# A change to a kernel

A Trainium2 kernel in raw Bass. Each change is traced through the code before it is run; then its result is given, and at the end why.

## The inputs

From the reference program:

~~~python
D_MODEL = 1024
BATCH = 1
SEQ = 512
DEPTH = 2
CTX_LEN = 256
GRID_W = 64
N_BRANCH = 4
BRANCH_WIDTH = 256
RET_HEADS = 4
RET_DK = 64
RET_DV = 64
RET_CHUNK = 128
RET_THETA = 10000.0
GLA_HEADS = 4
GLA_DK = 64
GLA_DV = 64
GLA_RANK = 16
GLA_TAU = 16.0
GLA_CHUNK = 64
GQA_HEADS = 4
GQA_KV_HEADS = 2
GQA_DH = 64
DIFF_HEADS = 4
DIFF_DQK = 32
DIFF_DV = 64
Q_BLOCK = 128
ROPE_THETA = 10000.0
D_FF = 2816
CONV_W = 3
RMS_EPS = 1e-6
IN_WIDTH = sum(w for _, w in IN_SPLITS)
kernel_name = 'hybrid_parallel_ret_gla_gqa_diff_convffn'
_drawn_inputs = setup_inputs
def setup_inputs(seed: int = 0) -> dict:
    key = jax.random.key(seed)
    ks = iter(jax.random.split(key, 32))
    def nrm(shape, s):
        return jax.random.normal(next(ks), shape, jnp.float32) * s
    L = DEPTH
    ret_logit = jnp.log(2.0 ** (5.0 + jnp.arange(RET_HEADS, dtype=jnp.float32)) - 1.0)
    return {
        'x': nrm((BATCH, SEQ, D_MODEL), 1.0),
        'c': nrm((BATCH, D_MODEL), 1.0),
        'ctx': nrm((BATCH, CTX_LEN, D_MODEL), 1.0),
        'c_ctx': nrm((D_MODEL,), 1.0),
        'w_mod': nrm((L, D_MODEL, 6 * D_MODEL), 0.5 * D_MODEL ** -0.5),
        'b_mod': nrm((L, 6 * D_MODEL), 0.02),
        'norm1': 1.0 + nrm((L, D_MODEL), 0.02),
        'norm2': 1.0 + nrm((L, D_MODEL), 0.02),
        'w_in': nrm((L, D_MODEL, IN_WIDTH), D_MODEL ** -0.5),
        'ret_decay': ret_logit[None, None, :] + nrm((L, 2, RET_HEADS), 0.1),
        'gla_gate_up': nrm((L, 2, GLA_RANK, GLA_HEADS * GLA_DK), GLA_RANK ** -0.5),
        'gla_gate_b': nrm((L, 2, GLA_HEADS * GLA_DK), 0.1),
        'gla_norm': 1.0 + nrm((L, GLA_DV), 0.02),
        'gqa_qnorm': 1.0 + nrm((L, GQA_DH), 0.02),
        'gqa_knorm': 1.0 + nrm((L, GQA_DH), 0.02),
        'dif_qnorm': 1.0 + nrm((L, DIFF_DQK), 0.02),
        'dif_knorm': 1.0 + nrm((L, DIFF_DQK), 0.02),
        'dif_lambda': nrm((L, 4, DIFF_DQK), 0.1),
        'dif_subln': 1.0 + nrm((L, DIFF_DV), 0.02),
        'w_branch': nrm((L, N_BRANCH, BRANCH_WIDTH, D_MODEL), BRANCH_WIDTH ** -0.5),
        'w_out': nrm((L, D_MODEL, D_MODEL), D_MODEL ** -0.5),
        'w_up': nrm((L, D_MODEL, 2 * D_FF), D_MODEL ** -0.5),
        'conv_w': nrm((L, CONV_W, D_FF), CONV_W ** -0.5),
        'conv_b': nrm((L, D_FF), 0.02),
        'w_down': nrm((L, D_FF, D_MODEL), D_FF ** -0.5),
    }
def setup_inputs(seed=0):
    import zlib
    import numpy as np
    out = dict(_drawn_inputs(seed))
    spreads = {}
    factors = {'norm1': 6.057,
     'norm2': 6.457,
     'gla_gate_b': 7.786,
     'gla_norm': 8.0,
     'gqa_qnorm': 8.0,
     'gqa_knorm': 8.0,
     'dif_qnorm': 8.0,
     'dif_knorm': 8.0,
     'dif_lambda': 8.0,
     'dif_subln': 8.0,
     'conv_b': 8.0}
    for name, (base, spread) in spreads.items():
        noise = np.random.default_rng([zlib.crc32(name.encode()), seed]).standard_normal(out[name].shape)
        drawn = base * np.exp(spread * noise) if base else spread * noise
        out[name] = jnp.asarray(drawn.astype(out[name].dtype))
    for name, factor in factors.items():
        out[name] = (out[name] * factor).astype(out[name].dtype)
    return out
~~~

## The kernel

This version passes the check below. Parts that the changes do not touch are left out, as marked.

~~~python
import math
from contextlib import ExitStack
import numpy as np
import concourse.bass as bass
import concourse.mybir as mybir
from concourse.alu_op_type import AluOpType as ALU
F32 = mybir.dt.float32
F32R = mybir.dt.float32r
U8 = mybir.dt.uint8
ACT = mybir.ActivationFunctionType
AX = mybir.AxisListType.X
P = 128
D = 1024
KT = D // P
LAT, CTX = 512, 256
T = LAT + CTX
TL, TC = LAT // P, CTX // P
NT = TL + TC
DEPTH = 2
GRID_W = 64
DFF = 2816
FT = DFF // P
MODT = 6 * D // P
RANK = 16
EPS = 1e-6
GATES = 3360
RING = 4
# ... lines 28 to 33 stand in the diff
    "gla": dict(n=1, feat=[1024, 1152, 1280, 1408, 2048], nq=2, tok=[1536, 1664, 1792, 1920]),
    "gqa": dict(n=2, feat=[2080, 2208, 2336], nq=2, tok=[2464]),
    "dif": dict(n=3, feat=[2592, 2720, 2848, 2976], nq=2, tok=[3104, 3232]),
}
BEFORE = {"gla": "ret", "gqa": "gla", "dif": "gqa"}
VA_BMOD, VA_N1, VA_N2, VA_CB, VA_ROWS = 0, MODT, MODT + KT, MODT + 2 * KT, MODT + 2 * KT + FT
VB_CW, VB_C, VB_QN, VB_ROWS = 0, 3 * FT, 3 * FT + 2 * KT, 3 * FT + 2 * KT + 4
SMALL = [("ident", P), ("ones", P), ("sum64", P), ("sum32", P), ("perm64", P), ("perm32", P),
         ("tri", 2 * P), ("rest", 2 * P), ("two", P), ("swap", P)]
def constants():
# ... lines 44 to 50 left out
    for d in (64, 32):
        c[f"sum{d}"] = (j // d == i // d).astype(f) / d
        half = d // 2
        first = i % d < half
# ... lines 55 to 76 left out
class Tally:
    def __init__(self):
        self.count, self.at = {}, {}
    def add(self, sem, key, by=1):
        self.count[sem] = self.count.get(sem, 0) + by
        self.at[key] = (sem, self.count[sem], 0)
    def loop(self, keys, iters, by=1):
        per = {}
        for sem, key in keys:
            per[sem] = per.get(sem, 0) + by
        seen = {}
        for sem, key in keys:
            seen[sem] = seen.get(sem, 0) + by
            self.at[key] = (sem, self.count.get(sem, 0) + seen[sem], per[sem])
        for sem, n in per.items():
            self.count[sem] = self.count.get(sem, 0) + n * iters
class Chain:
    def __init__(self, eng, sem):
        self.eng, self.sem, self.n, self.it = eng, sem, 0, None
    def __call__(self, ins):
        ins.then_inc(self.sem, 1)
# ... lines 98 to 102 left out
    def enter(self, i, per):
        self.it, self.start = (i, per), self.n
    def leave(self, iters):
        i, per = self.it
        assert self.n - self.start == per, (self.n - self.start, per)
        self.n, self.it = self.start + per * iters, None
def schedule(depth=DEPTH):
    ev = Tally()
    chunk, fill, fills = {}, {}, [0] * 4
# ... lines 112 to 114 left out
    def split_chunks(keys, iters):
        for n, key in enumerate(keys):
            splits[key] = keys[n - 1]
        ev.loop([("split_ready", ("split", key, j)) for key in keys for j in range(2)], iters)
        ev.loop([("half_used", ("half", key)) for key in keys], iters)
    def chunks(keys, iters=1):
        for n, key in enumerate(keys):
            chunk[key] = (nch[0] + n, len(keys) if iters > 1 else 0)
        nch[0] += len(keys) * iters
    def take(key, p, ready=None, iters=1, per=0):
        fill[key] = (p, fills[p], per, ready)
        fills[p] += 1
        if ready is None:
            ev.add(f"full{p}", ("full", key))
    for l in range(depth):
# ... lines 130 to 141 left out
        for which in (1, 2):
            if which == 2:
# ... lines 144 to 215 left out
                keys = [("g", l, u, b) for u in range(4) for b in range(5)]
# ... lines 217 to 242 left out
        keys = []
        for u in range(4):
            keys += [("up", l, u)] + ([("mod", l + 1, m) for m in BEHIND_UP[u]] if l + 1 < depth else [])
        chunks(keys, FT // 2)
        for k in range(KT):
            ev.add("stream_split", ("hsplit", l, 2, k))
        split_chunks([("up", l, u) for u in range(4)], FT // 2)
        base = list(fills)
        for u in range(4):
            take(("up", l, u), u, "chunk")
# ... lines 253 to 262 stand in the diff
        ev.add("final_ready", ("fr", t))
    return ev, chunk, fill, splits
def between_projections(l):
    keys = [(kind[0], l, b, n) for b in ("ret", "gla", "gqa", "dif") for kind in ("feat", "tok")
            for n in range(len(BR[b][kind]))]
    left = list(range(MOD0, MODT)) if l == 0 else []
    extra = len(left) - len(keys)
    return {key: [left.pop(0) for _ in range(2 if n < extra else 1)] for n, key in enumerate(keys) if left}
def close(fill, fills, base, iters, keys):
    per = [a - b for a, b in zip(fills, base)]
    for key in keys:
# ... lines 274 to 277 left out
def bass_hybrid_backbone(nc, A, out):
    ev, chunk, fill, splits = schedule()
    ctx = ExitStack()
    with ctx:
        def sb(name, shape, dt=F32):
            return ctx.enter_context(nc.sbuf_tensor(name, shape, dt))
        xT = sb("xT", [P, KT, T])
# ... lines 285 to 299 left out
        modv = sb("modv", [P, MODT, 2])
        arena_at = nc.sbuf_base
        arena = sb("arena", [P, (FT + 2 + KT) * T])
        w_hi = sb("w_hi", [P, 2, KT // 2, P], F32R)
        w_lo = sb("w_lo", [P, 2, KT // 2, P], F32R)
        one = sb("one", [P, 1])
# ... lines 306 to 322 left out
        S = {}
        for name in (["consts", "ident_in", "vectors_in", "x_in", "out_done", "chunk_done", "dve", "act", "pool"]
# ... lines 325 to 327 left out
            S[name] = ctx.enter_context(nc.semaphore(name))
        def at(key, i=0):
            sem, n, per = ev.at[key]
            return S[sem], n + per * i if per else n
        def sem(key):
            return S[ev.at[key][0]]
        def chunk_no(key, i=0):
            n, per = chunk[key]
            return n, (n + per * i if per else n)
        def slot(key):
            return ring[:, chunk[key][0] % RING]
        def half_free(key, j, i):
            other, before = splits[key], i if splits[key] != last_split(key) else i - 1
# ... lines 341 to 346 left out
        def landed(key, i=0):
            n, per = chunk[key]
            return S[f"landed{n % RING}"], 16 * (n // RING + 1) + (16 * (per // RING) * i if per else 0)
        def room(key, i=0):
            p, n, per, _ = fill[key]
            assert n > 0
            return S[f"freed{p}"], n + per * i if per else n
        def filled(key, i=0, ck=None):
            ready = fill[key][3]
            if ready is None:
                return at(("full", key), i)
            if ready == "chunk":
                return S["chunk_done"], chunk_no(ck or key, i)[1] + 1
            return at(ready, i)
        def emptied(key, i=0):
            p, n, per, _ = fill[key]
            return S[f"freed{p}"], n + 1 + (per * i if per else 0)
        def psum(key):
            return pair[fill[key][0]]
        def freed(key):
            return S[f"freed{fill[key][0]}"]
        def fullsem(key):
            return S[f"full{fill[key][0]}"]
        def segs(w):
            return [(0, min(w, LAT))] + ([(LAT, w)] if w > LAT else [])
# ... lines 372 to 389 left out
        W = {l: (T if l < last else LAT) for l in range(DEPTH)}
        NQ = {l: W[l] // P for l in range(DEPTH)}
# ... lines 392 to 413 left out
        G = {}
# ... lines 415 to 431 left out
        ff = arena[:, 0:FT * T].rearrange("p (c t) -> p c t", t=T)
        conv = arena[:, FT * T:(FT + 2) * T].rearrange("p (c t) -> p c t", t=T)
        rests = nc.alloc_sbuf_tensor_at("rests", [P, KT, T], F32R, offset=hT_at)
        lead = {1: nc.alloc_sbuf_tensor_at("lead1", [P, KT, T], F32R, offset=arena_at),
# ... lines 436 to 461 left out
        def _(sp):
            def load(key, src, i=None, k=KT, w=P, ahead=0):
                n, now = chunk_no(key, 0 if i is None else i)
                if n >= RING or i is not None:
                    if ahead >= 0:
                        sp.wait_ge(S["chunk_done"], now - RING + 1 + ahead)
                sp.dma_start(slot(key)[:, 0:k, 0:w], src).then_inc(S[f"landed{n % RING}"], 16)
# ... lines 469 to 473 left out
            for l in range(DEPTH):
# ... lines 475 to 495 left out
                with sp.Fori(0, 2) as i:
                    for u in range(4):
                        for b in range(4):
                            load(("g", l, u, b), wg[bass.ds(4 * i + u + KT * b, 1)].squeeze(0), i, ahead=b // 3)
                        load(("g", l, u, 4), wb[bass.ds(4 * i + u, 1)].squeeze(0), i, ahead=-1)
                wo = A["w_out"][l].rearrange("(k p) (c n) -> c p k n", p=P, n=P)
                with sp.Fori(0, 2) as i:
                    for u in range(4):
                        load(("out", l, u), wo[bass.ds(4 * i + u, 1)].squeeze(0), i)
                wu = A["w_up"][l].rearrange("(k p) (s c n) -> s c p k n", p=P, s=2, n=P)
                if l < last:
                    wn = A["w_mod"][l + 1].rearrange("(k p) (c n) -> c p k n", p=P, n=P)
                with sp.Fori(0, FT // 2) as i:
                    for u in range(4):
                        load(("up", l, u), wu[u % 2, bass.ds(2 * i + u // 2, 1)].squeeze(0), i)
                        for m in (BEHIND_UP[u] if l < last else ()):
# ... lines 512 to 521 stand in the diff
            def projection(key, rhs, width, i=0, M=P, kt=KT, first=False):
                pe.wait_ge(*room(key, i))
                acc = psum(key)
                pe.wait_ge(*landed(key, i))
                for a, b in segs(width):
                    for k in range(kt):
                        if first:
                            pe.wait_ge(*at(("h", key[1], 1, k)))
                        mm = pe.matmul(acc[0:M, a:b], slot(key)[:, k, 0:M], rhs[:, k, a:b], start=k == 0, stop=k == kt - 1)
                mm.then_inc(S["chunk_done"], 1)
            def split_projection(key, which, width, i):
                pe.wait_ge(*room(key, i))
                acc = psum(key)
                for j in range(2):
                    if key in (("g", key[1], 0, 0), ("up", key[1], 0)):
                        pe.wait_ge(*at(("hsplit", key[1], which, KT // 2 * (j + 1) - 1)))
                    pe.wait_ge(*at(("split", key, j), i))
                    for a, b in segs(width):
                        for k in range(KT // 2):
                            n = KT // 2 * j + k
                            pe.matmul(acc[:, a:b], w_hi[:, j, k], lead[which][:, n, a:b], start=n == 0, stop=False)
# ... lines 543 to 548 stand in the diff
                pe.wait_ge(*landed(key))
                for t in range(tiles):
                    for k in range(KT):
                        mm = pe.matmul(acc[:, t * P:(t + 1) * P], hT[:, k, t * P:(t + 1) * P], slot(key)[:, k],
                                       start=k == 0, stop=k == KT - 1)
                mm.then_inc(S["chunk_done"], 1)
            def modulation(key, col, i=0):
                pe.wait_ge(*landed(key, i))
                for k in range(KT):
                    mm = pe.matmul(pair[3][:, col], slot(key)[:, k], cs[:, :, k], start=k == 0, stop=k == KT - 1)
                mm.then_inc(S["chunk_done"], 1)
            def norm(l, which):
                pe.wait_ge(*room(("norm", l, which)))
# ... lines 562 to 567 left out
            def mean_squares(l, b, n):
                pe.wait_ge(*room(("qkn", l, b, n)))
# ... lines 570 to 574 left out
            def rotate(l, b, n):
                pe.wait_ge(*room(("rope", l, b, n)))
# ... lines 577 to 583 left out
            def retention(l):
                b = "ret"
                def step(now, before):
                    if now:
                        t, h = now
                        pe.wait_ge(*room(("s", l, b, t, h)))
# ... lines 590 to 609 left out
            def values_ready(l, b, t, h):
                if h == 0:
                    pe.wait_ge(*room(("o", l, b, t)))
# ... lines 613 to 622 left out
            def softmax(l, b):
                maps = 2 if b == "dif" else 1
                def scores(t, h):
                    for m in range(maps):
                        pe.wait_ge(*room(("s", l, b, t, h, m)))
                        acc = psum(("s", l, b, t, h, m))
                        if b == "dif":
                            lo, n, qi, ki = 64 * (h % 2) + 32 * m, 32, h // 2, 2 + h // 2
                        else:
                            lo, n, qi, ki = 64 * (h % 2), 64, h // 2, 2 if h // 2 == h % 2 else 3
# ... lines 633 to 636 left out
                def step(now, before):
                    if before:
                        values_ready(l, b, *before)
                    if now:
                        t, h = now
                        pe.wait_ge(*room(("pt", l, b, t, h)))
# ... lines 643 to 671 left out
            def gla(l):
# ... lines 673 to 681 left out
                def update(t):
                    pe.wait_ge(*room(("U", l, t)))
# ... lines 684 to 691 left out
                for t in range(NT):
                    la = G["la"][t // 2][:, 512 * (t % 2):512 * (t % 2) + 512]
                    pe.wait_ge(*room(("cum", l, t)))
                    acc = psum(("cum", l, t))
                    pe.wait_ge(*at(("la", l, t // 2)))
                    for d in range(2):
                        for c in range(2):
                            lo = d * 256 + c * P
# ... lines 700 to 702 left out
                    pe.wait_ge(*room(("rest", l, t)))
# ... lines 704 to 710 left out
                    pe.wait_ge(*room(("ktok", l, t)))
# ... lines 712 to 716 left out
                def diagonal(t):
                    ts = slice(t * P, (t + 1) * P)
                    pe.wait_ge(*room(("diag", l, t)))
                    acc = psum(("diag", l, t))
                    for h in range(4):
                        pb = 64 * (h % 2)
                        lo = 512 * (h % 2) + P * (h // 2)
# ... lines 724 to 727 left out
                for t in range(NQ[l]):
                    for n in range(len(LEVELS)):
                        pe.wait_ge(*room(("lev", l, t, n)))
                        acc = psum(("lev", l, t, n))
                        pe.wait_ge(*at(("qk", l, t, n)))
                        for h in range(4):
                            pb = 64 * (h % 2)
                            lo = 512 * (h % 2) + P * (h // 2)
# ... lines 736 to 740 left out
                    pe.wait_ge(*room(("o", l, "gla", t)))
                    acc = psum(("o", l, "gla", t))
                    pe.wait_ge(*emptied(("lev", l, t, len(LEVELS) - 1)))
                    for c in range(2):
                        for part in range(3):
                            for s in range(2):
                                pb, lo = 64 * s, 512 * s + 64 * c
# ... lines 748 to 754 left out
            def turn_outputs(l, b):
# ... lines 756 to 759 left out
                for c in range(2):
                    pe.wait_ge(*room(("y", l, b, c)))
# ... lines 762 to 767 left out
            for k in range(KT):
                if k >= 4:
                    pe.wait_ge(*room(("x", k)))
# ... lines 771 to 776 left out
            for i in range(2 * DEPTH):
                pe.wait_ge(*room(("vec", i)))
# ... lines 779 to 781 left out
            pe.wait_ge(S["set0"], 1)
            for l in range(DEPTH):
                if l == 0:
                    pe.wait_ge(*emptied(("vec", 3)))
                    with pe.Fori(0, MOD0 // 4) as i:
# ... lines 787 to 793 stand in the diff
                def behind(key):
                    for m in between.get(key, []):
                        modulation(("modx", l, m), slice(MODCOL + 2 * m, MODCOL + 2 * m + 2))
                norm(l, 1)
                for b in ("ret", "gla", "gqa", "dif"):
                    nf, nt = len(BR[b]["feat"]), len(BR[b]["tok"])
                    lag = 4 if b == "ret" else 2
                    for j in range(nf + lag):
                        if j < nf:
                            projection(("f", l, b, j), hT, W[l] if is_q(b, j) else T, M=32 if BR[b]["feat"][j] == 2048 else P,
                                       first=b == "ret" and j == 0)
# ... lines 805 to 833 left out
                with pe.Fori(0, 2) as i:
                    for u in range(4):
                        for b in range(4):
                            split_projection(("g", l, u, b), 1, W[l], i)
                        pe.wait_ge(*landed(("g", l, u, 4), i))
                        for b in range(4):
                            pe.wait_ge(*room(("yb", l, u, b), i))
# ... lines 841 to 845 left out
                            mm.then_inc(fullsem(("yb", l, u, b)) if b < 3 else S["chunk_done"], 1)
                pe.wait_ge(*at(("merged", l, 3), 1))
                with pe.Fori(0, 2) as i:
                    for u in range(4):
                        projection(("out", l, u), mT, W[l], i)
                norm(l, 2)
                with pe.Fori(0, FT // 2) as i:
                    for u in range(4):
                        split_projection(("up", l, u), 2, W[l], i)
                        for m in (BEHIND_UP[u] if l < last else ()):
                            pe.wait_ge(*room(("up", l, 3), i))
# ... lines 857 to 873 stand in the diff
                acc = psum(("final", t))
                for k in range(KT):
                    mm = pe.transpose(acc[:, k * P:(k + 1) * P], xT[:, k, t * P:(t + 1) * P], ident)
                mm.then_inc(fullsem(("final", t)), 1)
        @block.gpsimd
        def _(pool):
            link = Chain(pool, S["pool"])
            for dst, src in loads[N_HW:]:
# ... lines 882 to 894 stand in the diff
                pool.wait_ge(*emptied(("U", l, NT - 1)))
                order = [(t, n) for t in range(NQ[l]) for n in range(len(LEVELS))]
                for m, (t, n) in enumerate(order):
                    if m >= 2:
                        pool.wait_ge(*at(("qk", l, *order[m - 2])))
                    h = LEVELS[n]
                    side = [G["dd"][(len(LEVELS) * t + n) % 2][:, s].rearrange("p c (n s h) -> p c n s h", s=2, h=h) for s in range(2)]
                    for d in range(2):
                        bb = bT[:, 2 * d:2 * d + 2, t * P:(t + 1) * P].rearrange("p c (n s h) -> p c n s h", s=2, h=h)
                        border = bb[:, :, :, 0, h - 1:h] if d == 0 else bb[:, :, :, 1, 0:1]
                        ref = border.to_broadcast([P, 2, P // (2 * h), h])
                        pool.tensor_tensor(side[0][:, :, :, 1 - d], bb[:, :, :, 1 - d], ref, ALU.subtract)
                        ins = pool.tensor_tensor(side[1][:, :, :, d], ref, bb[:, :, :, d], ALU.subtract)
                    ins.then_inc(sem(("dd", l, t, n)), 1)
            for l in range(DEPTH):
                gla_exponents(l)
                with pool.Fori(0, 2) as i:
                    link.enter(i, 4 * 4 * 2)
                    for u in range(4):
                        for b in range(4):
                            split(("g", l, u, b), i)
                    link.leave(2)
                with pool.Fori(0, FT // 2) as i:
                    link.enter(i, 4 * 2)
# ... lines 919 to 924 stand in the diff
            for dst, src in loads[4:N_HW]:
                act.dma_start(dst, src).then_inc(S["consts"], 16)
            act.wait_ge(S["set7"], 1)
            for dst, src in late_loads:
                act.dma_start(dst, src).then_inc(S["consts"], 16)
            for k in range(KT):
                act.wait_ge(*filled(("x", k)))
                acc = psum(("x", k))
                act.activation(xT[:, k], acc[:, 0:T], ACT.Copy).then_inc(freed(("x", k)), 1)
# ... lines 934 to 939 left out
            def norm(l, which):
                w = W[l] if which == 2 else T
                act.wait_ge(*filled(("norm", l, which)))
                acc = psum(("norm", l, which))
                act.activation(rs[:, 0:w], acc[:, 0:w], ACT.Sqrt, bias=eps).then_inc(freed(("norm", l, which)), 1)
                act.wait_ge(*at(("modr", l, 0 if l == 0 and which == 1 else 1)))
                for k in range(KT):
                    act.wait_ge(*at(("scaled", l, which, k)))
                    for s, (x, y) in enumerate(segs(w)):
                        ins = act.activation(hT[:, k, x:y], tb[:, k % 2, x:y], ACT.Identity,
                                             scale=a1[:, which - 1, k, s:s + 1],
                                             bias=modv[:, 24 * (which - 1) + k, s:s + 1])
                    ins.then_inc(sem(("h", l, which, k)), 1)
            def out_of_psum(dst, key, w, scale=1.0):
                act.wait_ge(*filled(key))
                acc = psum(key)
                act.activation(dst, acc[0:dst.shape[0], 0:w], ACT.Copy, scale=scale).then_inc(freed(key), 1)
# ... lines 957 to 959 left out
            def root(l, b, n):
                w = W[l] if is_q(b, n) else T
                act.wait_ge(*filled(("qkn", l, b, n)))
                acc = psum(("qkn", l, b, n))
                act.activation(prep[:, 1, 0:w], acc[:, 0:w], ACT.Sqrt, bias=eps).then_inc(freed(("qkn", l, b, n)), 1)
            def softmax(l, b):
# ... lines 966 to 968 left out
                def transposed(n):
                    t, h = order[n]
                    lo = 0 if t < TL else LAT
                    if n >= 2:
                        act.wait_ge(*at(("pv", l, b, *order[n - 2])))
                    act.wait_ge(*filled(("pt", l, b, t, h)))
                    acc = psum(("pt", l, b, t, h))
                    act.activation(pt_s[:, h % 2, lo:T], acc[:, lo:T], ACT.Copy).then_inc(freed(("pt", l, b, t, h)), 1)
                for n, (t, h) in enumerate(order):
                    lo = 0 if t < TL else LAT
                    if n >= 2:
                        act.wait_ge(*filled(("pt", l, b, *order[n - 2])))
                    for m in range(maps):
# ... lines 982 to 984 left out
                        act.activation(prob[:, h % 2, m, lo:T], pair[fill[key][0]][:, lo:T], ACT.Exp, scale=scale,
                                       bias=nmx[:, c:c + 1],
                                       accum_out=rsum[t % 2][:, 4 * m + h:4 * m + h + 1]).then_inc(freed(key), 1)
# ... lines 988 to 991 left out
            def gla(l):
# ... lines 993 to 997 left out
                for t in range(NT):
                    ts = slice(t * P, (t + 1) * P)
                    act.wait_ge(*filled(("cum", l, t)))
# ... lines 1001 to 1004 left out
                    act.activation(el[:, 2:4, t:t + 1], cum[:, 2:4, 0:1], ACT.Exp).then_inc(freed(("cum", l, t)), 1)
                    if t >= 2:
                        act.wait_ge(*emptied(("ktok", l, t - 2)))
                    act.wait_ge(*filled(("rest", l, t)))
                    acc = psum(("rest", l, t))
                    act.activation(G["ex"][t % 2], acc[:, 0:512], ACT.Exp).then_inc(freed(("rest", l, t)), 1)
# ... lines 1011 to 1018 left out
            for l in range(DEPTH):
                norm(l, 1)
                for b in ("ret", "gla", "gqa", "dif"):
                    nf, nt = len(BR[b]["feat"]), len(BR[b]["tok"])
                    for j in range(nf + nt):
# ... lines 1024 to 1027 left out
                        else:
                            n = j - nf
                            tiles = NQ[l] if n >= 2 else NT
# ... lines 1031 to 1087 left out
        def _(dve):
# ... lines 1089 to 1114 left out
            def modulation(l, part, first, end):
# ... lines 1116 to 1121 left out
                for w in range(2):
                    if first <= 24 * w + 8 < end:
                        nv = vec[:, 2 * l, VA_N1 + KT * w:VA_N1 + KT * (w + 1)].unsqueeze(2).to_broadcast([P, KT, 2])
                        ins = dve.scalar_tensor_tensor(out=a1[:, w], in0=modv[:, 24 * w + 8:24 * w + 16], scalar=1.0, in1=nv,
# ... lines 1126 to 1152 left out
            def split_stream(l, which, k):
                w = W[l]
                hi, h = lead[which][:, k, 0:w], hT[:, k, 0:w]
# ... lines 1156 to 1158 left out
            def prep_tiles(l, b):
                cos_sin = {"ret": 0, "gqa": 2, "dif": 4}[b]
                tiles = len(BR[b]["feat"])
# ... lines 1162 to 1239 left out
            def softmax(l, b):
# ... lines 1241 to 1243 left out
                def maxima(n):
                    t, h = order[n]
                    lo = 0 if t < TL else LAT
# ... lines 1247 to 1263 left out
                def differ(n):
                    t, h = order[n]
                    lo = 0 if t < TL else LAT
# ... lines 1267 to 1276 left out
                def transposed(n):
                    t, h = order[n]
                    lo = 0 if t < TL else LAT
# ... lines 1280 to 1300 left out
            def gla(l):
                for n in range(len(BR["gla"]["feat"])):
                    dve.wait_ge(*emptied(("f", l, "gla", n)))
                for g in range(NT // 2):
# ... lines 1305 to 1307 left out
                    dve.tensor_tensor(lx.rearrange("p (t n) -> p t n", t=2), acc[:].rearrange("p (t n) -> p t n", t=2),
                                      gate_b[:, l].unsqueeze(1).to_broadcast([P, 2, 512]), ALU.add).then_inc(freed(("logit", l, g)), 1)
                    dve.wait_ge(*emptied(("logit", l, g)))
                    dve.scalar_tensor_tensor(out=la, in0=lx, scalar=-1.0, in1=lx, op0=ALU.mult, op1=ALU.min).then_inc(
                        sem(("abs", l, g)), 1)
                    dve.wait_ge(*at(("abs", l, g)))
                for g in range(NT // 2):
                    dve.wait_ge(*at(("ln", l, g)))
                    dve.scalar_tensor_tensor(out=G["la"][g], in0=G["lx"][g], scalar=0.0, in1=G["la"][g], op0=ALU.min,
                                             op1=ALU.subtract).then_inc(sem(("la", l, g)), 1)
                    dve.wait_ge(*at(("la", l, g)))
                def take_update(t):
                    dve.wait_ge(*filled(("U", l, t)))
# ... lines 1321 to 1323 left out
                    dve.tensor_copy(G["U"][64:128, t], blocks[64:128, :, 64:128]).then_inc(freed(("U", l, t)), 1)
                    dve.wait_ge(*emptied(("U", l, t)))
                for t in range(NT):
                    if t >= 2:
                        take_update(t - 2)
                    dve.wait_ge(*filled(("ktok", l, t)))
                    acc = psum(("ktok", l, t))
                    dve.wait_ge(*emptied(("rest", l, t)))
                    for d in range(2):
                        ins = dve.tensor_tensor(G["kd"][t % 2][:, 256 * d:256 * d + 256], acc[:, 0:256],
                                                G["ex"][t % 2][:, 256 * d:256 * d + 256], ALU.mult)
                    ins.then_inc(freed(("ktok", l, t)), 1)
# ... lines 1336 to 1343 left out
                def state_step(s):
                    for d in range(2):
                        cur, nxt = orders[d][s], orders[d][s + 1]
                        for c in (2 * d, 2 * d + 1):
                            ins = dve.scalar_tensor_tensor(out=G["S"][:, nxt, c], in0=G["S"][:, cur, c],
# ... lines 1349 to 1351 left out
                def weighted(t, n):
                    ts = slice(t * P, (t + 1) * P)
                    dve.wait_ge(*at(("e", l, t, n)))
                    if n >= 2:
                        dve.wait_ge(*filled(("lev", l, t, n - 2)))
                    e = G["dd"][(len(LEVELS) * t + n) % 2]
                    dve.tensor_tensor(G["ql"][n % 2], q[:, 0:2, ts], e[:, 0], ALU.mult)
                    dve.tensor_tensor(G["kl"][n % 2], q[:, 2:4, ts], e[:, 1], ALU.mult).then_inc(sem(("qk", l, t, n)), 1)
                    dve.wait_ge(*at(("qk", l, t, n)))
                weighted(0, 0)
                for t in range(NQ[l]):
                    ts = slice(t * P, (t + 1) * P)
                    qt = q[:, 0:2, ts].unsqueeze(1).to_broadcast([P, 2, 2, P])
                    def select(n):
                        dve.wait_ge(*filled(("lev", l, t, n)))
# ... lines 1367 to 1373 left out
                    dve.wait_ge(*filled(("diag", l, t)))
                    acc = psum(("diag", l, t))
                    dve.tensor_tensor(G["pt"], acc[:].rearrange("p (s c t) -> p s c t", s=2, t=P)[:, :, 0:2],
                                      K["two"].unsqueeze(1).unsqueeze(1).to_broadcast([P, 2, 2, P]), ALU.mult).then_inc(freed(("diag", l, t)), 1)
# ... lines 1378 to 1389 left out
            def finish(l, b):
# ... lines 1391 to 1400 left out
                ins = dve.tensor_tensor(o4, o4, oss[:, 0:4 * nq].unsqueeze(2).to_broadcast([P, 4 * nq, 64]), ALU.mult)
                if b != "ret":
                    link(ins)
                    ins = dve.tensor_tensor(o4, o4, onorm[:, 0 if b == "gla" else 1, l].unsqueeze(1).to_broadcast([P, 4 * nq, 64]),
                                            ALU.mult)
                if b != "dif":
                    link(ins)
                    dve.wait_ge(*at(("osilu", l, b)))
                    oc = o_sb[:, 0:nq].rearrange("p t (c n) -> p c t n", c=2)
# ... lines 1410 to 1422 stand in the diff
                            ins = dve.scalar_tensor_tensor(out=xs, in0=acc[:, x:y],
                                                           scalar=modv[:, bass.ds(g0 + 4 * i + u, 1), s], in1=xs,
                                                           op0=ALU.mult, op1=ALU.add)
                        ins.then_inc(freed(key), 1)
                        dve.wait_ge(*emptied(key, i))
                for u in range(4):
                    dve.wait_ge(*emptied((kind, l, u), 1))
            for l in range(DEPTH):
# ... lines 1431 to 1451 left out
                with dve.Fori(0, 2) as i:
                    link.enter(i, per)
                    for u in range(4):
                        m = mT[:, bass.ds(4 * i + u, 1), 0:w].squeeze(1)
                        for b in range(4):
                            key = ("yb", l, u, b)
                            dve.wait_ge(*emptied(("g", l, u, b), i))
                            dve.wait_ge(*filled(key, i, ck=("g", l, u, 4)))
                            acc = psum(key)
                            if b == 0:
                                dve.tensor_tensor(m, acc[:, 0:w], sig[:, b, 0:w], ALU.mult).then_inc(freed(key), 1)
                                dve.wait_ge(*emptied(key, i))
                            else:
                                dve.tensor_tensor(prod[:, 0:w], acc[:, 0:w], sig[:, b, 0:w], ALU.mult).then_inc(freed(key), 1)
                                dve.wait_ge(*emptied(key, i))
                                ins = dve.tensor_tensor(m, m, prod[:, 0:w], ALU.add)
                                if b < 3:
                                    link(ins)
                                else:
                                    ins.then_inc(sem(("merged", l, u)), 1)
# ... lines 1472 to 1476 left out
                with dve.Fori(0, FT // 2) as i:
                    link.enter(i, 2 * len(segs(w)))
                    for u in range(2):
                        dve.wait_ge(*filled(("up", l, 2 * u), i))
# ... lines 1481 to 1483 left out
                        for x, y in segs(w):
                            left = dve.scalar_tensor_tensor(out=cu[:, x + 1:y], in0=acc[:, x:y - 1],
                                                            scalar=cw[:, bass.ds(2 * i + u, 1)], in1=cu[:, x + 1:y],
                                                            op0=ALU.mult, op1=ALU.add)
                            link(left)
                        for x, y in segs(w):
                            right = dve.scalar_tensor_tensor(out=cu[:, x:y - 1], in0=acc[:, x + 1:y],
                                                             scalar=cw[:, bass.ds(2 * FT + 2 * i + u, 1)], in1=cu[:, x:y - 1],
                                                             op0=ALU.mult, op1=ALU.add)
                        right.then_inc(freed(("up", l, 2 * u)), 1)
                        dve.wait_ge(*emptied(('up', l, 2 * u), i))
                        dve.wait_ge(*at(("cs", l, u), i))
                        dve.wait_ge(*filled(("up", l, 2 * u + 1), i))
                        acc = psum(("up", l, 2 * u + 1))
                        dve.tensor_tensor(ff[:, bass.ds(2 * i + u, 1), 0:w].squeeze(1), cu[:, 0:w], acc[:, 0:w],
# ... lines 1499 to 1505 stand in the diff
                dve.tensor_copy(res[:, t], acc[:, 0:D]).then_inc(sem(("fr", t)), 1)
                dve.wait_ge(*at(('fr', t)))
_INS = ["x", "c", "ctx", "c_ctx", "w_mod", "b_mod", "norm1", "norm2", "w_in", "ret_decay", "gla_gate_up", "gla_gate_b",
        "gla_norm", "gqa_qnorm", "gqa_knorm", "dif_qnorm", "dif_knorm", "dif_lambda", "dif_subln", "w_branch", "w_out",
        "w_up", "conv_w", "conv_b", "w_down"]
# ... lines 1511 to 1523 left out
~~~

## The check

Each version is built for the chip and then run in the instruction-level simulator with its race detector on. The run must end, and the outputs must be finite and agree with the reference within bounds. A version can fail by a data race, a semaphore race, a deadlock, NaN or inf, wrong values, a read of memory that it has not written, or a refusal by the build. The simulator fills memory that was never written with NaN and refuses most reads of bytes that still belong to an earlier tile.

## Change 1, to the kernel above

~~~diff
--- before.py
+++ after.py
@@ -28,6 +28,7 @@
 MOD0 = 16
 MODCOL = 768
 BEHIND_UP = [(), (0, 1), (2, 3), ()]
+BLOCKS = [KT] * (FT // KT) + [FT % KT]
 LEVELS = [64, 32, 16, 8, 4, 2, 1]
 BR = {
     "ret": dict(n=0, feat=[0, 128, 256, 384], nq=2, tok=[512, 640, 768, 896]),
@@ -253,10 +254,13 @@
         close(fill, fills, base, FT // 2, [("up", l, u) for u in range(4)])
         ev.loop([("conv_centre", ("cc", l, u)) for u in range(2)], FT // 2)
         ev.loop([("conv_silu", ("cs", l, u)) for u in range(2)], FT // 2)
-        chunks([("down", l, u, j) for u in range(4) for j in range(3)], 2)
+        keys = [("down", l, u, j) for j in range(len(BLOCKS)) for u in range(4)]
+        chunks(keys, 2)
+        split_chunks(keys, 2)
+        ev.loop([("hidden_split", ("ff", l, j, k)) for j, n in enumerate(BLOCKS) for k in range(n)], 2)
         base = list(fills)
         for u in range(4):
-            take(("down", l, u), u % 2, "chunk")
+            take(("down", l, u), u, "chunk")
         close(fill, fills, base, 2, [("down", l, u) for u in range(4)])
     for t in range(TL):
         take(("final", t), t)
@@ -512,10 +516,9 @@
                             load(("mod", l + 1, m), wn[bass.ds(4 * i + m, 1)].squeeze(0), i)
                 wd = A["w_down"][l].rearrange("(k p) (c n) -> c p k n", p=P, n=P)
                 with sp.Fori(0, 2) as i:
-                    for u in range(4):
-                        for j in range(3):
-                            k = min(8, FT - 8 * j)
-                            load(("down", l, u, j), wd[bass.ds(4 * i + u, 1), :, 8 * j:8 * j + k].squeeze(0), i, k=k)
+                    for j, k in enumerate(BLOCKS):
+                        for u in range(4):
+                            load(("down", l, u, j), wd[bass.ds(4 * i + u, 1), :, KT * j:KT * j + k].squeeze(0), i, k=k)
             sp.wait_ge(S["out_done"], 16 * TL)
         @block.tensor
         def _(pe):
@@ -543,6 +546,21 @@
                             pe.matmul(acc[:, a:b], w_hi[:, j, k], rests[:, n, a:b], start=False, stop=False)
                             mm = pe.matmul(acc[:, a:b], w_lo[:, j, k], lead[which][:, n, a:b], start=False, stop=n == KT - 1)
                     mm.then_inc(sem(("half", key)) if j == 0 else S["chunk_done"], 1)
+            def down_projection(l, u, j, tiles, i):
+                key = ("down", l, u, j)
+                acc = psum(("down", l, u))
+                for half, ks in enumerate((range(KT // 2), range(KT // 2, tiles))):
+                    if u == 0:
+                        pe.wait_ge(*at(("ff", l, j, ks[-1]), i))
+                    pe.wait_ge(*at(("split", key, half), i))
+                    for a, b in segs(W[l]):
+                        for k in ks:
+                            w_hi_k, w_lo_k = w_hi[:, half, k - ks[0]], w_lo[:, half, k - ks[0]]
+                            first, end = j == 0 and k == 0, KT * j + k == FT - 1
+                            pe.matmul(acc[:, a:b], w_hi_k, lead[2][:, k, a:b], start=first, stop=False)
+                            pe.matmul(acc[:, a:b], w_hi_k, rests[:, k, a:b], start=False, stop=False)
+                            mm = pe.matmul(acc[:, a:b], w_lo_k, lead[2][:, k, a:b], start=False, stop=end)
+                    mm.then_inc(sem(("half", key)) if half == 0 else S["chunk_done"], 1)
             def token_projection(key, tiles):
                 pe.wait_ge(*room(key))
                 acc = psum(key)
@@ -787,7 +805,7 @@
                         for u in range(4):
                             modulation(("mod", l, u), bass.ds(MODCOL + 8 * i + 2 * u, 2), i)
                 else:
-                    pe.wait_ge(*emptied(("up", l - 1, 3), FT // 2 - 1))
+                    pe.wait_ge(*emptied(("down", l - 1, 3), 1))
                     for m in range(4 * (FT // 2), MODT):
                         modulation(("modx", l, m), slice(MODCOL + 2 * m, MODCOL + 2 * m + 2))
                 between = between_projections(l)
@@ -857,17 +875,11 @@
                             modulation(("mod", l + 1, m), bass.ds(MODCOL + 8 * i + 2 * m, 2), i)
                 pe.wait_ge(*emptied(("up", l, 3), FT // 2 - 1))
                 with pe.Fori(0, 2) as i:
-                    for u in range(4):
-                        pe.wait_ge(*room(("down", l, u), i))
-                        acc = psum(("down", l, u))
-                        for j in range(3):
-                            key = ("down", l, u, j)
-                            pe.wait_ge(*landed(key, i))
-                            for x, y in segs(W[l]):
-                                for k in range(min(8, FT - 8 * j)):
-                                    mm = pe.matmul(acc[:, x:y], slot(key)[:, k], ff[:, 8 * j + k, x:y],
-                                                   start=j == 0 and k == 0, stop=8 * j + k == FT - 1)
-                            mm.then_inc(S["chunk_done"], 1)
+                    for j, tiles in enumerate(BLOCKS):
+                        for u in range(4):
+                            if j == 0:
+                                pe.wait_ge(*room(("down", l, u), i))
+                            down_projection(l, u, j, tiles, i)
             pe.wait_ge(*emptied(("down", last, 3), 1))
             for t in range(TL):
                 pe.wait_ge(*room(("final", t)))
@@ -882,13 +894,15 @@
                 pool.dma_start(dst, src).then_inc(S["vectors_in"], 16)
             pool.memset(one[:], 1.0).then_inc(sem(("one",)), 1)
             pool.wait_ge(*at(("one",)))
-            def split(key, i):
+            def split(key, i, tiles=KT):
                 pool.wait_ge(*landed(key, i))
                 for j in range(2):
-                    w = slot(key)[:, KT // 2 * j:KT // 2 * (j + 1)]
+                    w = slot(key)[:, KT // 2 * j:min(KT // 2 * (j + 1), tiles)]
+                    n = w.shape[1]
+                    hi, lo = w_hi[:, j, 0:n], w_lo[:, j, 0:n]
                     pool.wait_ge(*half_free(key, j, i))
-                    link(pool.tensor_tensor(w_hi[:, j], w, one[:].unsqueeze(2).to_broadcast([P, KT // 2, P]), ALU.mult))
-                    pool.tensor_tensor(w_lo[:, j], w, w_hi[:, j].bitcast(F32), ALU.subtract).then_inc(
+                    link(pool.tensor_tensor(hi, w, one[:].unsqueeze(2).to_broadcast([P, n, P]), ALU.mult))
+                    pool.tensor_tensor(lo, w, hi.bitcast(F32), ALU.subtract).then_inc(
                         sem(("split", key, j)), 1)
             def gla_exponents(l):
                 pool.wait_ge(*emptied(("cum", l, NT - 1)))
@@ -919,6 +933,12 @@
                     for u in range(4):
                         split(("up", l, u), i)
                     link.leave(FT // 2)
+                with pool.Fori(0, 2) as i:
+                    link.enter(i, 4 * 2 * len(BLOCKS))
+                    for j, tiles in enumerate(BLOCKS):
+                        for u in range(4):
+                            split(("down", l, u, j), i, tiles)
+                    link.leave(2)
         @block.scalar
         def _(act):
             link = Chain(act, S["act"])
@@ -1410,13 +1430,48 @@
                     ins = dve.tensor_tensor(oc, oc, v[:, 2:4, 0:nq], ALU.mult)
                 ins.then_inc(sem(("onorm", l, b)), 1)
                 dve.wait_ge(*at(('onorm', l, b)))
+            def down(l):
+                w = W[l]
+                def split_hidden(i, j):
+                    for k in range(BLOCKS[j]):
+                        before, pi = (("down", l, 3, j - 1), i) if j else (("down", l, 3, len(BLOCKS) - 1), i - 1)
+                        if pi >= 0:
+                            if k < KT // 2:
+                                dve.wait_ge(*at(("half", before), pi))
+                            else:
+                                dve.wait_ge(S["chunk_done"], chunk_no(before, pi)[1] + 1)
+                        hi, f = lead[2][:, k, 0:w], ff[:, KT * j + k, 0:w]
+                        link(dve.tensor_copy(hi, f))
+                        dve.tensor_tensor(rests[:, k, 0:w], f, hi.bitcast(F32), ALU.subtract).then_inc(
+                            sem(("ff", l, j, k)), 1)
+                        dve.wait_ge(*at(("ff", l, j, k), i))
+                def add(i, u):
+                    key = ("down", l, u)
+                    dve.wait_ge(*filled(key, i, ck=("down", l, u, len(BLOCKS) - 1)))
+                    acc = psum(key)
+                    for s, (x, y) in enumerate(segs(w)):
+                        xs = xT[:, 4 * i + u, x:y]
+                        g = 40 + 4 * i + u
+                        ins = dve.scalar_tensor_tensor(out=xs, in0=acc[:, x:y], scalar=modv[:, g, s:s + 1], in1=xs,
+                                                       op0=ALU.mult, op1=ALU.add)
+                    ins.then_inc(freed(key), 1)
+                    dve.wait_ge(*emptied(key, i))
+                split_hidden(0, 0)
+                for i in range(2):
+                    for j in range(1, len(BLOCKS)):
+                        split_hidden(i, j)
+                    for u in range(3):
+                        add(i, u)
+                    if i == 0:
+                        split_hidden(1, 0)
+                    add(i, 3)
             def residual(kind, l):
-                g0 = 16 if kind == "out" else 40
+                g0 = 16
                 segments = segs(W[l])
                 with dve.Fori(0, 2) as i:
                     for u in range(4):
                         key = (kind, l, u)
-                        dve.wait_ge(*filled(key, i, ck=key if kind == "out" else ("down", l, u, 2)))
+                        dve.wait_ge(*filled(key, i, ck=key))
                         acc = psum(key)
                         for s, (x, y) in enumerate(segments):
                             xs = xT[:, bass.ds(4 * i + u, 1), x:y].squeeze(1)
@@ -1499,7 +1554,7 @@
                                           ALU.mult).then_inc(freed(("up", l, 2 * u + 1)), 1)
                         dve.wait_ge(*emptied(('up', l, 2 * u + 1), i))
                     link.leave(FT // 2)
-                residual("down", l)
+                down(l)
             for t in range(TL):
                 dve.wait_ge(*filled(("final", t)))
                 acc = psum(("final", t))
~~~

### Trace

1. The diff, hunk by hunk.
 - `BLOCKS` = [8, 8, 6].
 - schedule: 12 down chunks per trip, now j outer and u inner; `split_chunks(keys, 2)`; 22 `hidden_split` events per trip; down takes pairs 0 to 3 instead of 0 and 1.
 - sync: loads follow the new order.
 - tensor: `down_projection`, three matmuls per tile from `w_hi`, `w_lo`, `lead[2]`, `rests`; layer 1's first wait moves from up 3 to down 3; the direct `landed` wait goes.
 - gpsimd: `split` takes `tiles`; a new loop of 24 links.
 - vector: `down(l)` unrolled, with `split_hidden` and `add`; `residual` serves only "out".

2. Counts. Per trip the down chunks advance by 12, and 12 % RING = 0, so `16 * (per // RING)` = 48 per trip stays exact for `landed`. Key (u, j) has index 4j+u in the schedule, the loads, the pool and the PE loop alike. `split_ready` gains 24 per trip, `half_used` 12, `hidden_split` 22. The pool declares `4 * 2 * len(BLOCKS)` = 24 and calls `link` once per half: 12 × 2 = 24. The assertion in `leave` holds.

3. Shapes of the short block. For j=2, tiles=6: half 0 is slot 0:4, n=4; half 1 is `min(8, 6)`, so 4:6, n=2. The hi and lo slices are `[:, j, 0:2]`, the broadcast is [P, 2, P], and PE indexes `k - ks[0]` = 0, 1 for k = 4, 5. The load fills `slot(key)[:, 0:6]`. Nothing unwritten is read. GpSimd touches only SBUF here.

4. Is the ring slot protected without PE's `landed` wait? The pool's `pool.wait_ge(*landed(key, i))` precedes its reads; `split_ready` rises on the subtraction, PE waits on it, and `chunk_done` rises on PE's last matmul. The reload of a slot waits for `chunk_done >= now - 3`, which follows all of these.

5. Reuse of `w_hi` and `w_lo`. `half_free` chooses `i` or `i - 1` by `last_split(key)`, and the rest of it is among lines left out. The first down key has `splits[key]` = ("down", l, 3, 2). If `last_split` returns that key, trip 0 waits for the totals before down: half 12 − 12 beyond the base, chunk index 11 − 12 + 1 = 0 beyond it, both reached by the up loop. Were it tied to "g" and "up" only, trip 0 would wait for its own last chunk. The deciding lines are left out; no printed line shows such a tie, so no fault is drawn from this.

6. First write of `lead[2]` and `rests`. `split_hidden(0, 0)` has pi = −1 and no wait. Can up's matmuls still be reading? The DVE's last up trip executed `dve.wait_ge(*filled(("up", l, 2 * u + 1), i))` for u=1, which is `chunk_done` past ("up", l, 3) in trip 10. That is the last chunk of the up loop, since `BEHIND_UP[3]` is empty. All up reads are complete.

7. Do these buffers overlap `ff`? `ff` is `arena[:, 0:FT * T]`, `lead[2]` starts at `arena_at + 4 * (FT + 2) * T`, and `rests` lies on the bytes of hT. They are disjoint. `ff` itself was written by DVE, each write followed by `dve.wait_ge(*emptied(('up', l, 2 * u + 1), i))`, so the copy reads landed data. The Trainium skill's Vector engine page warns that the drain does not make a same-engine read safe; this wait and the `link` between copy and subtraction supply the semaphore.

8. Middle and last overwrites. For j=1, k=0..3 waits for half of ("down", l, 3, 0): base+4 in trip 0. PE runs u=0..3 in order, so four half-0 passes are finished. k=4..7 waits for `chunk_done` at index 3 + 1. For j=2, the half wait is base+8 and chunk index 7 + 1. For i=1, j=0 they are base+12 and index 11 + 1. Tiles 6 and 7, not written in block 2, were last read in block 1, earlier than that wait.

9. PE's side. For u=0 it waits for `("ff", l, j, 3)` before half 0 and for `("ff", l, j, 7)`, or 5 in block 2, before half 1. With i=1 the targets rise by 22. The later u find the same data, as their matmuls follow in order.

10. PSUM accumulation. Each u owns a pair; columns 0:512 and 512:768 are separate banks. `first` is true once per segment, at j=0, k=0, on the hi product; later products add. The end is KT*2+5 = 21 = FT−1 on the lo product. Interleaving u between blocks leaves the other banks' bits alone. By the Trainium skill's PSUM page a starting matmul clears bits over its whole bank, not data.

11. Pair 3 also holds modulation columns from 768. Could a down accumulation lose its bits to a modulation matmul, which has its own start? Layer 0 issues columns for m < 44 only in the up loop; 44 to 47 now wait for `emptied(("down", l - 1, 3), 1)`. Finished modulation data keep their values while down uses 512:768, just as they do under up 3. Without that changed wait PE could have written beside DVE's read of the bank; with it, it cannot.

12. Room and freeing. `take` per pair is now one per trip, and `close` derives per from the fills. PE waits for `room` at j=0 for each u; trip 1 needs `add(0, u)`, whose increment comes from the last segment's instruction. `filled` with ck (u, 2) makes `add` read only after the last block.

13. Is there a cycle? DVE issues `add(0, 0..2)`, `split_hidden(1, 0)`, then `add(0, 3)`. The split waits only for trip 0's last chunk, which needs data already split. PE in trip 1 can run u=0..2, then waits for `add(0, 3)`, which needs nothing from trip 1. DVE's block 1 then waits for u=3 of block 0, which follows. No cycle.

14. Vector operands. `modv[:, g, s:s + 1]` is [P, 1]; `add` has one PSUM input and one SBUF input. g runs 40 to 47, xT columns 0 to 7. Outside a loop `link` has `it` None after `leave`; its wait lines are left out, unchanged.

15. Next layer. ACT overwrites hT, the bytes of `rests`, after `("scaled", l, 1, k)`, which DVE issues after `add(1, 3)`, hence after PE's last down chunk. Final transposes wait for `emptied(("down", last, 3), 1)`. That DVE release follows the earlier adds.

16. Names and numbers. `hidden_split` needs an entry in S, whose full list is left out; no conclusion is drawn. The three products hi·hi, hi·lo and lo·hi are the ones up already uses, so the dropped lo·lo term is small.

17. Weighing: no printed line yields a failure. The riskiest access is the unguarded first write of `lead[2]` and `rests`, closed by the `filled(("up", l, 3))` wait in DVE's last up trip. What remains uncertain is the unseen `last_split`. The forecast is that the version will pass.

Verdict before the run: it passes the check (chance of passing: 83 in 100).

### Result

The version passed the check.

## Why change 1 passed

A near version failed with a data race:

~~~text
PsumBankConflict: PSUM bank conflict (core 0): DVE READ(pair3) and the earlier PE WRITE(pair3) both use PSUM bank 7, partitions 0-31, and nothing orders them: the earlier instruction is PE instruction #7783 and engine DVE is only synchronized with PE instructions through #7773.
Prior Instruction I-6349 :  PE Matmult out=[dt.float32@pair3_set+858:[[1024, 128], [1, 2]]] in=[dt.float32@tiny_set+41:[[256, 128], [8, 2]], dt.float32@ring_set+128:[[4096, 128], [1, 128]]] start_tensor_calc=False stop_tensor_calc=False tile_size=(128, 128) tile_position=(0, 0) 
[cut]
~~~

From that version to this one:

~~~diff
--- before.py
+++ after.py
@@ -806,5 +806,5 @@
                             modulation(("mod", l, u), bass.ds(MODCOL + 8 * i + 2 * u, 2), i)
                 else:
-                    pe.wait_ge(*emptied(("up", l - 1, 3), FT // 2 - 1))
+                    pe.wait_ge(*emptied(("down", l - 1, 3), 1))
                     for m in range(4 * (FT // 2), MODT):
                         modulation(("modx", l, m), slice(MODCOL + 2 * m, MODCOL + 2 * m + 2))
~~~

The easiest break was PSUM bank 7. The change moves `take(("down", l, u), u, "chunk")` from `u % 2` to `u`, so down's fourth column now accumulates in pair 3, whose columns from `MODCOL` = 768 hold modulation results. In layer 0, `segs(768)` makes DVE's `add(1, 3)` read pair 3 columns 512:768, in the same bank as those columns. PE's next writes there are layer 1's modulation for m = 44 to 47.

`pe.wait_ge(*emptied(("down", l - 1, 3), 1))` holds these until `add(1, 3)` has incremented `freed`. The near version waited for up 3 instead, which is emptied before down begins, so nothing held PE behind that read. Its message shows this: the write at column 858 is 768 + 2·45, so m = 45, and it meets a DVE read of pair3 in bank 7. That read is `add(1, 3)`: `add(0, 3)` is already ordered before PE's trip 1 writes to pair 3 by `room`, and the one changed wait orders PE only behind DVE's work up to `add(1, 3)`. Before the change the old wait sufficed, because down used only pairs 0 and 1.

The rule is in both the message and the Trainium skill's PSUM page: two engines must be ordered by bank and quadrant, even at disjoint columns. By that page the unordered pair raises a collision error on the chip when the two accesses overlap in time; not run.

The trace in hindsight. The forecast was right. Step 11 decided it: it found the shared bank and the changed wait that orders PE behind DVE's read. One phrase there is too wide: "Layer 0 issues columns for m < 44 only in the up loop" holds only for layer 1's values. Layer 0's own columns are issued earlier, m = 0 to 15 before `norm(l, 1)` and 16 to 47 behind the projections; the conclusion stands. Step 17 named the first write of `lead[2]` as riskiest, but the near version broke on step 11's bank. Step 5 (`last_split`), step 15 (where `scaled` is issued) and step 16 (`hidden_split` in `S`) rested on left-out lines; the pass shows that none of them fails the check.

To carry over. When an accumulation moves to a PSUM pair that also holds other results, list the next write by another engine to each of its banks and check that its wait names the new last reader, not the old one, even where the columns are disjoint.
